# A change to a kernel

A Trainium2 kernel in raw Bass. Each change is traced through the code before it is run; then its result is given, and at the end why.

## The inputs

From the reference program:

~~~python
D_MODEL = 1024
BATCH = 1
SEQ = 256
DEPTH = 1
N_HEADS = 8
N_KV = 2
HEAD_DIM = 64
HPG = N_HEADS // N_KV
NSA_WIDTH = N_HEADS * HEAD_DIM
KV_WIDTH = N_KV * HEAD_DIM
ROPE_DIM = HEAD_DIM // 4
ROPE_THETA = 500000.0
CMP_BLOCK = 32
CMP_STRIDE = 16
SLC_BLOCK = 64
N_SLC = 16
WINDOW = 512
Q_BLOCK = 128
PHI_HIDDEN = 256
N_BRANCH = 3
LRU_WIDTH = D_MODEL
LRU_BLOCKS = 8
LRU_BD = LRU_WIDTH // LRU_BLOCKS
LRU_C = 8.0
CONV_W = 4
D_FF = 4 * D_MODEL
EPS = 1e-6
NEG = -1e30
FORCE_SCORE = 1e4
COL_WIDTHS = (NSA_WIDTH,) + (KV_WIDTH,) * 6 + (N_BRANCH * N_HEADS, LRU_WIDTH, LRU_WIDTH, 2 * D_MODEL)
IN_COLS = sum(COL_WIDTHS)
DEPTH_2 = 2
D_FF_2 = 2816
D_MIX = D_MODEL
N_KV_HEADS = 2
GROUP = N_HEADS // N_KV_HEADS
ATTN_W = N_HEADS * HEAD_DIM
KV_W = N_KV_HEADS * HEAD_DIM
CONV_CH = D_MIX - ATTN_W
CONV_WIDTH = 31
WINDOW_2 = 128
BLOCK = 128
ROT_DIM = HEAD_DIM // 4
PLE_DIM = 256
IN_W = ATTN_W + 2 * KV_W + 2 * CONV_CH
_drawn_inputs = setup_inputs
def setup_inputs(seed=0):
    out = dict(first_inputs(seed))
    for name, value in second_inputs(seed + 1).items():
        if name != "x":
            out[name + "_2"] = value
    return out
def setup_inputs(seed=0):
    import zlib
    import numpy as np
    out = dict(_drawn_inputs(seed))
    spreads = {}
    factors = {'norm1_w': 6.987,
     'q_norm_w': 8.0,
     'k_norm_w': 8.0,
     'phi_k_pos': 8.0,
     'phi_v_pos': 64.0,
     'conv_b': 3.979,
     'lru_ba': 22.187,
     'lru_bx': 8.0,
     'norm2_w': 3.159,
     'ffn1_norm_2': 8.0,
     'mix_norm_2': 3.561,
     'sinks_2': 44.008,
     'conv_ln_g_2': 37.936,
     'conv_ln_b_2': 43.544,
     'attn_out_norm_2': 46.048,
     'conv_out_norm_2': 48.432,
     'ffn2_norm_2': 8.0,
     'ple_norm_2': 59.728,
     'final_norm_2': 8.677,
     'conv_b_2': 8.0}
    for name, (base, spread) in spreads.items():
        noise = np.random.default_rng([zlib.crc32(name.encode()), seed]).standard_normal(out[name].shape)
        drawn = base * np.exp(spread * noise) if base else spread * noise
        out[name] = __import__('jax').numpy.asarray(drawn.astype(out[name].dtype))
    for name, factor in factors.items():
        out[name] = (out[name] * factor).astype(out[name].dtype)
    return out
~~~

## The kernel

This version passes the check below. Parts that the changes do not touch are left out, as marked.

~~~python
from contextlib import ExitStack
import numpy as np
import concourse.bass as bass
from concourse import mybir
F32 = mybir.dt.float32
F32R = mybir.dt.float32r
I32 = mybir.dt.int32
ALU = mybir.AluOpType
ACT = mybir.ActivationFunctionType
AX_X = mybir.AxisListType.X
P = 128
S = 256
TT = S // P
D = 1024
KD = D // P
COLS = 512
UNIT_K = 2
EPS = 1e-6
NEG = -1e30
HEADS, HD, KV = 8, 64, 2
PAIRS = HEADS // 2
# ... lines 22 to 24 left out
CMP_BLOCK, CMP_STRIDE = 32, 16
NCMP = (S - CMP_BLOCK) // CMP_STRIDE + 1
ROWS_C = KV * NCMP
KPHI = CMP_BLOCK * HD // P
PHI = 256
# ... lines 30 to 40 left out
QUAD = P // KC
PHI_PART = P // QUAD
# ... lines 43 to 48 left out
HALFW = COLS // 2
UPS = FF2 // HALFW
STAGE, SPLIT = 8, 4
# ... lines 52 to 56 left out
STATS = dict(rstd=0, attn=TT, ple=2 * TT, e=4 * TT, half=5 * TT, q=7 * TT, conv=8 * TT, warm=9 * TT, last=11 * TT)
C_STATS = 14 * TT
C_ID, C_EPS, C_M1, C_M2, C_ROPE, C_ROPEC, C_CMASK, C_ROWOK, C_INV, C_SEL, C_SELM, C_FOLD, C_END = np.cumsum(
    [0, P, 1, S, S, TT * 2 * ROT, 2 * ROT, TT * NCMP, TT, HALF, HEADS * NCMP, HEADS, QUAD]).tolist()
C_EARLY = C_M1
# ... lines 62 to 66 left out
    def slot(self, n):
        assert all(c % n == 0 for _, c in self.terms)
        return self.const % n
# ... lines 70 to 77 left out
def wait(eng, sem, count, times=1):
    v = count.value(times)
    if not isinstance(v, int) or v > 0:
        eng.wait_ge(sem, v)
# ... lines 82 to 91 left out
    def at(self, name, k=0, layer=None, step=None, per_step=0):
        n, looped = self.start[name]
        assert looped == (layer is not None), name
        return Count(n + k, [(layer, self.per_layer), (step, per_step)])
# ... lines 96 to 126 left out
RSTD = Plan([("norm1", 1), ("norm2", 1)], [("La_norm", 1), ("Lmix", 1), ("Lb_norm", 1)])
ROOTS = Plan([("norm1", 1), ("qk", 1), ("kc", 1), ("lru", 2), ("norm2", 1)],
             [("La_norm", 1), ("Lmix", 1), ("Lb_norm", 1), ("Lple", 1)])
HIDDEN = Plan([("ff", NF)], [("La_hid", UPS), ("Lb_hid", UPS)])
RESIDUAL = Plan([("o", 2), ("d", 3)], [("La_dn", 2), ("Lout_a", 2), ("Lout_c", 2), ("Lb_dn", 2), ("Lgate", 3)])
# ... lines 132 to 135 left out
GATE_TURN = {("i", 0): ("gi", 0), ("i", 1): ("gi", 1), ("r", 0): ("gr", 0), ("r", 1): ("gr", 1),
# ... lines 137 to 177 left out
def build(nc, a, consts, out, layers=LAYERS):
    ctx = ExitStack()
    with ctx:
        def sb(name, shape, dt=F32, stack=ctx):
            return stack.enter_context(nc.sbuf_tensor(name, shape, dt))
        def sem(name):
            return ctx.enter_context(nc.semaphore(name))
# ... lines 185 to 193 left out
        ct = sb("ct", [P, C_END])
        stat = sb("stat", [P, C_STATS])
# ... lines 196 to 202 left out
        ident, eps = ct[:, C_ID:C_ID + P], ct[:, C_EPS:C_EPS + 1]
        masks = sb("masks", [P, 2, S], F32R)
        ident_r = sb("ident_r", [P, P], F32R)
        at = SBUF_FIRST + free_at_start - nc.sbuf_bytes_remaining
# ... lines 207 to 209 left out
        w_hi = sb("w_hi", [P, SPLIT, UNIT_K, COLS], F32R)
        w_lo = sb("w_lo", [P, SPLIT, UNIT_K, COLS], F32R)
# ... lines 212 to 214 left out
        xs = sb("xs", [P, TT, D])
# ... lines 216 to 284 left out
        sig = sb("sig", [P, TT, COLS], stack=lay)
# ... lines 286 to 299 left out
        acc = [ctx.enter_context(nc.psum_tensor(f"acc{i}", [P, TT, COLS], F32)) for i in range(2)]
        turn = [ctx.enter_context(nc.psum_tensor(f"turn{i}", [P, 512], F32)) for i in range(2)]
        pair = ctx.enter_context(nc.psum_tensor("pair", [P, 2, 512], F32))
        score, outp = pair[:, 0, :], pair[:, 1, :]
        s_x = [sem(f"s_x{c}") for c in range(2)]
        s_ident = sem("s_ident")
# ... lines 306 to 316 left out
        lo_done = sem("lo_done")
# ... lines 318 to 326 left out
        s_rstd = sem("s_rstd")
# ... lines 328 to 330 left out
        s_sums, s_roots = sem("s_sums"), sem("s_roots")
        s_h = sem("s_h")
# ... lines 333 to 377 left out
        s_sigs = sem("s_sigs")
        s_last = sem("s_last")
        s_normed = sem("s_normed")
        s_result = [sem(f"s_result{t}") for t in range(3)]
        s_rows = sem("s_rows")
        s_out = sem("s_out")
# ... lines 384 to 405 left out
        def evacuated(eng, name, layer=None):
            n = CHUNKS.at(name, 0, layer)
            wait(eng, acc_free[n.slot(2)], n.lap(2) + 1)
# ... lines 409 to 416 left out
        def shifted_pairs(half, blocks, bank):
            for c in blocks:
                for k in range(2):
                    for i in range(2):
                        quad, at = 2 * k + i, TAPS2 - 1 - i
                        yield (u_t[quad * QUAD:(quad + 1) * QUAD, half * KC + c, at:at + S],
                               bank[c * QUAD:(c + 1) * QUAD, k * S:(k + 1) * S])
        block = ctx.enter_context(nc.Block())
        @block.sync
        def _(sp):
            def load(name, source, layer=None, step=None, per_step=0, k=0, units=None):
                for i in units if units is not None else range(N_UNITS[name]):
                    n = UNITS.at(name, i + k, layer, step, per_step)
                    t = tiles_of(name)
                    src = source(i * t, t)
                    if n.const >= STAGE:
                        wait(sp, lo_done, n + (1 - STAGE))
                    sp.dma_start(stage[:, n.slot(STAGE), 0:t, 0:width(name)],
                                 src).then_inc(landed[n.slot(STAGE)], 16)
            def vector_rows(dst, row, v, done):
                sp.dma_start(dst[row:row + v.shape[-1] // P, :], v.rearrange("(r p) -> r p", p=P)).then_inc(done, 16)
            def x_half(c):
                cols = slice(c * COLS, (c + 1) * COLS)
                sp.dma_start(h[:, :, cols], a["x"][0].rearrange("(t p) n -> p t n", p=P)[:, :, cols]).then_inc(s_x[c], 16)
            def plain(view, c0, w=COLS):
                return lambda k0, t: view[:, k0:k0 + t, c0:c0 + w]
            def of_layer(view, layer, c0, w=COLS, k_first=0):
                return lambda k0, t: view[bass.ds(layer, 1), :, k_first + k0:k_first + k0 + t, c0:c0 + w].rearrange(
# ... lines 445 to 451 stand in the diff
            from_in("ks", range(1, U))
            from_in("q")
            sp.dma_start(ct[:, C_EARLY:], consts[:, C_EARLY:]).then_inc(s_table, 16)
            for l in range(LAYERS):
                for name, v in [("ffn1", "ffn1_norm_2"), ("mix", "mix_norm_2"), ("ffn2", "ffn2_norm_2"),
                                ("attn", "attn_out_norm_2"), ("conv", "conv_out_norm_2"), ("conv_b", "conv_b_2"),
                                ("ln_g", "conv_ln_g_2"), ("ln_b", "conv_ln_b_2")]:
                    vector_rows(raw2, l * NV2 + V2[name], a[v][l], s_vecs2)
            sp.dma_start(sinks[:, :, :], a["sinks_2"].partition_broadcast(P)).then_inc(s_vecs2, 16)
            for t in range(TT):
                sp.dma_start(pos_i[:, t:t + 1], a["positions_2"][0, t * P:(t + 1) * P].unsqueeze(1)).then_inc(s_vecs2, 16)
# ... lines 463 to 466 left out
            with sp.Fori(0, NF // 2) as j:
# ... lines 468 to 472 left out
            def swiglu_loads(f, layer):
                load(f"L{f}_up0", of_layer(up2[f], layer, 0), layer)
                with sp.Fori(0, (UPS - 1) // 2) as j:
# ... lines 476 to 481 left out
            for layer in range(layers):
                swiglu_loads("a", layer)
                load("Lq", lambda k0, t: win2_flat[:, bass.ds(layer * KD + k0, t), 0:COLS], layer)
                for name in ["Lkv", "Lcg", "Lca"]:
                    load(name, of_layer(win2, layer, L_COL[name], width(name)), layer)
                for c in range(2):
                    load(f"Lple{c}", of_layer(wple, layer, c * COLS), layer)
                for part in range(2):
                    for c in range(2):
                        load(f"Lout_{'ac'[part]}{c}", of_layer(wout2, layer, c * COLS, k_first=4 * part), layer)
# ... lines 492 to 501 stand in the diff
            wait(pool, unit_used, Count(N_UNITS["ks"]))
            pool.dma_start(q_norm[:, :], a["q_norm_w"][0].partition_broadcast(P)).then_inc(s_small, 16)
            pool.dma_start(k_norms[:, :, :], a["k_norm_w"][0].partition_broadcast(P)).then_inc(s_small, 16)
            for i in range(2):
                w = a[["lru_wa", "lru_wx"][i]][0]
                pool.dma_start(w_gates[:, i, :, :], w.rearrange("n d e -> d n e")).then_inc(s_small, 16)
                w = a[["phi_k_w2", "phi_v_w2"][i]][0]
                pool.dma_start(w_phi2[:, i, :, :], w.rearrange("(k p) d -> p k d", p=P)).then_inc(s_small, 16)
            pool.memset(kb[:, :, :, :], 0.0).then_inc(s_zero, 1)
            for r in range(PHI_ROUNDS):
                i, part = divmod(r, PHI_ROUNDS // 2)
                if r == 3:
                    wait(pool, s_sums, ROOTS.at("qk", 1))
# ... lines 515 to 518 left out
            wait(pool, s_rstd, RSTD.at("norm2", 1))
            for l in range(LAYERS):
                pool.dma_start(rawt[:, l, :], a["conv_w_2"][l].rearrange("j (r p) -> (j r) p", p=P)).then_inc(s_raw, 16)
            wait(pool, s_h, RESIDUAL.at("d", 3))
            p_rows = a["p_2"].rearrange("l o (t p) n -> p (l o t) n", p=P)
            for layer in range(layers):
# ... lines 525 to 533 left out
            pool.wait_ge(s_emb, layers)
            pool.dma_start(gn[:, :], a["final_norm_2"].partition_broadcast(P)).then_inc(s_late, 16)
            pool.wait_ge(s_late, 16 * (layers + 1))
            pool.wait_ge(s_zero, 3)
        @block.scalar
        def _(act):
            def split(name, layer=None, step=None, per_step=0, k=0, units=None):
                for i in units if units is not None else range(N_UNITS[name]):
                    n = UNITS.at(name, i + k, layer, step, per_step)
                    wait(act, landed[n.slot(STAGE)], n.lap(STAGE) + 1, 16)
                    if n.const >= SPLIT:
                        wait(act, unit_used, n + (1 - SPLIT))
                    t, w = tiles_of(name), width(name)
                    act.activation(w_hi[:, n.slot(SPLIT), 0:t, 0:w], stage[:, n.slot(STAGE), 0:t, 0:w],
                                   ACT.Copy).then_inc(hi_done, 1)
# ... lines 549 to 551 left out
            def half_squares(c):
                cols, at = slice(c * COLS, (c + 1) * COLS), STATS["half"] + c * TT
# ... lines 554 to 569 left out
            def rms_boundary(last, norm, dst, gain, first, residual, layer=None, done=0):
# ... lines 571 to 576 left out
                wait(act, s_h, RESIDUAL.at(residual, 1, layer))
# ... lines 578 to 583 left out
                wait(act, s_h, RESIDUAL.at(residual, 2, layer))
# ... lines 585 to 590 left out
            def root(dst, name, scale=1.0, bias=None, layer=None, k=0):
                n = ROOTS.at(name, k + 1, layer)
                wait(act, s_sums, n)
                act.activation(dst, dst, ACT.Sqrt, bias=0.0 if bias is None else bias, scale=scale).then_inc(s_roots, 1)
            def turned_hi(dst, name, k, gain=None, layer=None, step=None, per_step=0, at=None):
                n = TURNS.at(name, k, layer, step, per_step)
                wait(act, turn_done, n + 1)
                bank = turn[n.slot(2)][:, :].rearrange("p (k s) -> p k s", k=2)
                at = 2 * k if at is None else at
                if gain is None:
                    act.activation(dst[:, bass.ds(at, 2), :], bank, ACT.Copy).then_inc(turn_hi, 1)
                else:
                    for i in range(2):
                        ins = act.activation(dst[:, at + i, :], bank[:, i, :], ACT.Copy, scale=gain[:, at + i:at + i + 1])
                    ins.then_inc(turn_hi, 1)
            def turned_copy(dst, name, k, layer=None):
                n = TURNS.at(name, k, layer)
                wait(act, turn_done, n + 1)
                act.activation(dst, turn[n.slot(2)][:, :].rearrange("p (k s) -> p k s", k=2),
                               ACT.Copy).then_inc(turn_free[n.slot(2)], 1)
            def joint_exps(name, m, s, exps, neg, sums, layer=None, sink=None):
# ... lines 612 to 616 left out
                for k in range(heads_in):
                    ins = act.activation(exps[:, s, k * w:(k + 1) * w], pair[:, k // per, k % per * w:(k % per + 1) * w],
                                         ACT.Exp, bias=neg[:, s, k:k + 1], accum_out=sums[:, s, k:k + 1])
                ins.then_inc(score_free, 1)
            def joint_exps_t(name, m, s, probs, layer=None):
                for i in range(2):
                    n = TURNS.at(f"{name}{m}t", i, layer)
                    wait(act, turn_done, n + 1)
                    act.activation(probs[:, s, i * COLS:(i + 1) * COLS], turn[n.slot(2)][:, :],
# ... lines 626 to 631 stand in the diff
                vector_rows(raw1, V1[name], v, s_const)
            act.dma_start(raw1[V1["conv_w"]:V1["conv_w"] + TAPS1 * KD, :],
                          a["conv_w"][0].rearrange("j (r p) -> (j r) p", p=P)).then_inc(s_const, 16)
            act.dma_start(raw1[V1["ba"]:V1["ba"] + KD, :], a["lru_ba"][0]).then_inc(s_const, 16)
            act.dma_start(raw1[V1["bx"]:V1["bx"] + KD, :], a["lru_bx"][0]).then_inc(s_const, 16)
            for name in ["k", "v"]:
                act.dma_start(raw1[V1["pos_" + name]:V1["pos_" + name] + KPHI, :],
                              a[f"phi_{name}_pos"][0].rearrange("(j l) d -> j (l d)", l=2)).then_inc(s_const, 16)
            act.wait_ge(s_ident, 16)
            act.activation(ident_r[:, :], ident, ACT.Copy)
# ... lines 642 to 653 left out
            root(stat[:, 0:TT], "norm1", bias=eps)
# ... lines 655 to 658 left out
            for i, at in enumerate([C_M1, C_M2]):
                ins = act.activation(masks[:, i, :], ct[:, at:at + S], ACT.Copy)
            ins.then_inc(s_masks, 1)
            def heads(b, lo, hi):
                return lambda t: acc[b][:, t, lo:hi].rearrange("p (n d) -> p n d", d=HD)
            b = chunk_done("ks")
            act.wait_ge(s_rstd, 1)
# ... lines 666 to 668 left out
            rows_scaled(lambda t: vv[:, t, 0, :], lambda t: acc[b][:, t, 3 * P:], ACT.Copy).then_inc(acc_free[b], 1)
            split("kw")
            b = chunk_done("q")
            rows_scaled(lambda t: qk[:, t, 0:HEADS, :], heads(b, 0, COLS), ACT.Copy).then_inc(acc_free[b], 1)
            for k in range(2):
                n = TURNS.at("z", k)
                wait(act, turn_done, n + 1)
                bank = turn[n.slot(2)][:, :].rearrange("p (k s) -> p k s", k=2)
                act.activation(z[0:HD, 2 * k:2 * k + 2, :], bank[0:HD, :, :], ACT.Copy)
                act.activation(z[HD:P, 2 * k:2 * k + 2, 0:S - 1], bank[HD:P, :, 1:S],
                               ACT.Copy).then_inc(turn_free[n.slot(2)], 1)
            def lru_rows(name, c):
                b = chunk_done(f"{name}{c}")
                rows_scaled(lambda t: gy[:, t, c * COLS:(c + 1) * COLS], lambda t: acc[b][:, t, :],
                            ACT.Copy).then_inc(acc_free[b], 1)
            def xr_in(k):
                turned_copy(x_rt[:, 2 * k:2 * k + 2, TAPS1 - 1:], f"xr{k // 2}", k % 2)
            def lru_gate(which, k):
                n = TURNS.at(*GATE_TURN[which, k])
                dst, bias = (lru_r, "ba") if which == "r" else (lru_i, "bx")
                wait(act, turn_done, n + 1)
                for m in range(2):
                    f = 2 * k + m
                    ins = act.activation(dst[:, f, :], turn[n.slot(2)][:, m * S:(m + 1) * S], ACT.Sigmoid,
                                         bias=vec1[:, V1[bias] + f:V1[bias] + f + 1])
# ... lines 694 to 696 left out
            def tanh_half(i):
# ... lines 698 to 701 left out
                else:
                    wait(act, s_sums, ROOTS.at("lru", 1))
# ... lines 704 to 711 left out
            def yr_gelu(c):
                evacuated(act, f"yr{c}")
                cols = gy[:, :, c * COLS:(c + 1) * COLS]
                act.activation(cols, cols, ACT.Gelu_apprx_tanh).then_inc(s_gelu, 1)
            def gate_rows(c):
# ... lines 717 to 719 left out
                elif c == 2:
                    wait(act, s_sums, ROOTS.at("lru", 2))
                rows_scaled(lambda t: gate[:, c, t, :], lambda t: acc[b][:, t, :], ACT.Copy).then_inc(acc_free[b], 1)
            def gate_sigmoid(c):
                evacuated(act, f"gm{c}")
                act.activation(gate[:, c, :, :], gate[:, c, :, :], ACT.Sigmoid).then_inc(s_gsig, 1)
            def out_round(k):
                turn_read(act, "yr", k)
                act.activation(lru_hi[:, 2 * k:2 * k + 2, :], xc[:, 2 * k:2 * k + 2, :], ACT.Copy).then_inc(s_lruhi, 1)
# ... lines 729 to 732 left out
            rows_scaled(lambda t: gsig[:, t, :, :], lambda t: acc[b][:, t, 2 * P:W_KW].rearrange("p (b n) -> p b n", b=3),
                        ACT.Copy).then_inc(acc_free[b], 1)
# ... lines 735 to 751 left out
            act.activation(ghid[:, :], score, ACT.Copy).then_inc(score_free, 1)
# ... lines 753 to 915 left out
            def embedding_squares(c):
                evacuated(act, f"Lple{c}", layer)
                for t in range(TT):
                    act.activation(hid2[:, t, :, :].rearrange("p t n -> p (t n)"), e_ple[:, t, c * COLS:(c + 1) * COLS],
                                   ACT.Square, scale=1.0 / D ** 0.5,
                                   accum_out=stat[:, STATS["ple"] + c * TT + t:STATS["ple"] + c * TT + t + 1]).then_inc(s_ple, 1)
            def warm(i):
                return stat[:, STATS["warm"] + i:STATS["warm"] + i + 1]
            for layer in range(layers):
# ... lines 925 to 929 left out
                wait(act, s_h, RESIDUAL.at("La_dn", 0, layer))
# ... lines 931 to 937 left out
                rows_scaled(lambda t: qk2[:, t, 0:HEADS, :], heads(bq, 0, COLS), ACT.Copy, "q").then_inc(acc_free[bq], 1)
                split("Lcg", layer, units=range(3))
                bk = chunk_done("Lkv", layer)
                wait(act, s_rstd, RSTD.at("Lmix", 1, layer))
                rows_scaled(lambda t: qk2[:, t, HEADS:HEADS + KV, :], heads(bk, 0, P), ACT.Copy).then_inc(s_krows, 1)
                for k in range(2):
                    turned_copy(qt2[:, 2 * k:2 * k + 2, :], "Lq", k, layer)
                rows_scaled(lambda t: vv2[:, t, :], lambda t: acc[bk][:, t, P:2 * P], ACT.Copy).then_inc(acc_free[bk], 1)
# ... lines 946 to 959 left out
                rows_scaled(lambda t: sig[:, t, :], lambda t: acc[b][:, t, :], ACT.Sigmoid).then_inc(acc_free[b], 1)
# ... lines 961 to 983 left out
                for r in range(2):
                    ins = act.activation(y[:, r, :], pair[:, 0, r * S:(r + 1) * S], ACT.Identity,
                                         bias=vec2[:, layer, V2["conv_b"] + r:V2["conv_b"] + r + 1])
# ... lines 987 to 993 left out
                act.activation(rows, rows, ACT.Sqrt, bias=eps).then_inc(s_rattn, 1)
# ... lines 995 to 998 left out
                act.activation(sig[:, 0, 0:S], score[:, 0:S], ACT.Sqrt, bias=eps).then_inc(score_free, 1)
                act.activation(warm(2), eps, ACT.Silu)
                split("Lout_c0", layer, units=[1])
                def silu_rows(n):
                    wait(act, s_yn, Count(n // 2 + 1, [(layer, 2)]))
                    act.activation(y[:, n, :], y[:, n, :], ACT.Silu, scale=vec2[:, layer, V2["ln_g"] + n:V2["ln_g"] + n + 1],
                                   bias=vec2[:, layer, V2["ln_b"] + n:V2["ln_b"] + n + 1]).then_inc(s_silu, 1)
                def rows_hi(n):
                    wait(act, s_silu, Count(n + 1, [(layer, KC)]))
                    act.activation(x_hi[:, 4 + n, :], y[:, n, :], ACT.Copy,
                                   scale=vec2[:, layer, V2["conv"] + n:V2["conv"] + n + 1]).then_inc(s_convhi, 1)
# ... lines 1010 to 1020 left out
                act.activation(warm(3), eps, ACT.Sqrt)
                wait(act, score_done, SCORES.at("Lsum", 3, layer))
                act.activation(stat[:, STATS["conv"]:STATS["conv"] + TT], score[:, 0:TT], ACT.Sqrt,
                               bias=eps).then_inc(score_free, 1)
                split("Lout_c1", layer, units=[1])
                embedding_squares(1)
                rms_boundary("Lout_c1", "Lb_norm", x2_hi, vec2[:, layer, V2["ffn2"]:V2["ffn2"] + KD], "Lb_up0", "Lout_c", layer, 2)
                root(stat[:, STATS["e"]:STATS["e"] + TT], "Lple", bias=eps, layer=layer)
                swiglu("b", raw_boundary, layer)
                split("Lgate1", layer, units=range(3))
                act.activation(warm(0), eps, ACT.Sigmoid)
                if layer + 1 == layers:
                    split("Lgate1", layer, units=[3])
                b = chunk_done("Lgate0", layer)
                act.activation(sig[:, :, :], acc[b][:, :, :], ACT.Sigmoid).then_inc(s_sigs, 1)
                if layer + 1 < layers:
                    split("Lgate1", layer, units=[3])
                if layer + 1 < layers:
                    split("La_up0", layer + 1, units=[0])
                wait(act, s_h, RESIDUAL.at("Lgate", 1, layer))
                if layer + 1 < layers:
                    half_squares(0)
                else:
                    last_squares(slice(0, COLS), 0)
                if layer + 1 < layers:
# ... lines 1046 to 1048 left out
                if layer + 1 < layers:
                    b = chunk_done("Lgate1", layer)
                    for q in range(2):
                        cols = slice(q * HALFW, (q + 1) * HALFW)
                        act.activation(sig[:, :, cols], acc[b][:, :, cols], ACT.Sigmoid).then_inc(s_sigs, 1)
            b = CHUNKS.at("Lgate1", 0, layers - 1).slot(2)
            act.wait_ge(s_rows, 1)
# ... lines 1056 to 1077 stand in the diff
            link, note, after = chain.link, chain.note, chain.after
            def split(name, layer=None, step=None, per_step=0, k=0, units=None):
                for i in units if units is not None else range(N_UNITS[name]):
                    n = UNITS.at(name, i + k, layer, step, per_step)
                    wait(dve, hi_done, n + 1)
                    t, w = tiles_of(name), width(name)
                    dve.tensor_tensor(w_lo[:, n.slot(SPLIT), 0:t, 0:w], stage[:, n.slot(STAGE), 0:t, 0:w],
                                      w_hi[:, n.slot(SPLIT), 0:t, 0:w].bitcast(F32), ALU.subtract).then_inc(lo_done, 1)
# ... lines 1086 to 1088 left out
            def rooted(ins, name, layer=None):
                ins.then_inc(s_sums, 1)
                wait(dve, s_roots, ROOTS.at(name, 1, layer))
            def row_factors(name, layer=None):
                wait(dve, s_squares, RSTD.at(name, 1, layer))
                at = STATS["half"]
                rooted(dve.tensor_tensor(stat[:, 0:TT], stat[:, at:at + TT], stat[:, at + TT:at + 2 * TT], ALU.add),
                       name, layer)
                dve.reciprocal(stat[:, 0:TT], stat[:, 0:TT]).then_inc(s_rstd, 1)
                wait(dve, s_rstd, RSTD.at(name, 1, layer))
            def rms_boundary(parts, norm, hi, lo, gain, first, layer=None, at=None, before=lambda: None, done=0):
                n_last, a = N_UNITS[parts[1]], min(3, N_UNITS[parts[1]] // 2)
                scale = 0.5 if "dn" in parts[1] else 1.0
                if at is not None:
                    scale = stat[:, STATS[at]:STATS[at] + TT]
                split(parts[1], layer, units=range(min(n_last, 3)))
                before()
                add_residual(parts[0], 0, scale, layer)
                split(parts[1], layer, units=range(3, min(n_last, a + 3)))
                early = 1 if n_last < SPLIT else 0
# ... lines 1109 to 1119 left out
            def turned_lo(hi, lo, name, k, gain=None, layer=None, step=None, per_step=0, at=None):
                n = TURNS.at(name, k, layer, step, per_step)
                wait(dve, turn_hi, HI_TURNS.at(name, k + 1, layer, step, per_step))
                bank = turn[n.slot(2)][:, :].rearrange("p (k s) -> p k s", k=2)
# ... lines 1124 to 1136 left out
            def add_residual(name, c, scale, layer=None):
# ... lines 1138 to 1147 left out
                dve.sem_inc(s_h, 1)
# ... lines 1149 to 1191 left out
            def mixed_in(name, m):
                n = TURNS.at(f"{name}{m}v")
                wait(dve, turn_done, n + 1)
                if m == 0:
                    dst, src = mixt[:, :, 0:P], turn[n.slot(2)][:, :].rearrange("p (n q) -> p n q", q=P)
                else:
                    dst = mixt[:, 2 * (m - 1):2 * m, P:S]
                    src = turn[n.slot(2)][:, 0:2 * P].rearrange("p (n q) -> p n q", q=P)
# ... lines 1200 to 1204 left out
            def joint_output(name, m, s, factors, mixed, i=None, layer=None, tmp=None):
                n = TURNS.at(f"{name}{m}v", i or 0, layer)
                wait(dve, turn_done, n + 1)
                bank = turn[n.slot(2)][:, 0:PAIRS * HD]
# ... lines 1209 to 1256 left out
            def zj_sum(i):
                turn_read(dve, "z", i)
                zi = z[:, 2 * i:2 * i + 2, :]
                src = bass.AP(zi.tensor, zi.offset, [zi.ap[0], [2, KPHI], [S, KV], [CMP_STRIDE, NCMP]])
# ... lines 1261 to 1605 left out
            for q in range(2):
                cols = slice(q * HALFW, (q + 1) * HALFW)
# ... lines 1608 to 1611 left out
            for layer in range(layers):
# ... lines 1613 to 1757 left out
                def embedding_normed(i):
                    if i in (U, U + 3):
                        c = int(i > U)
                        cols = slice(c * COLS, (c + 1) * COLS)
# ... lines 1762 to 1784 left out
                def gated_residual(cols, k, rows=slice(0, TT)):
                    wait(dve, s_sigs, Count(k + 1, [(layer, 3)]))
                    here = slice(cols.start % COLS, cols.start % COLS + cols.stop - cols.start)
                    link(dve.tensor_tensor(sig[:, rows, here], sig[:, rows, here], e_ple[:, rows, cols], ALU.mult))
                    dve.tensor_tensor(h[:, rows, cols], h[:, rows, cols], sig[:, rows, here], ALU.add).then_inc(s_h, 1)
                def normed(cols, rows=slice(0, TT)):
                    n = rows.stop - rows.start
                    return dve.tensor_tensor(xs[:, rows, cols], h[:, rows, cols],
                                             gn[:, cols].unsqueeze(1).to_broadcast([P, n, cols.stop - cols.start]),
                                             ALU.mult)
                if layer + 1 == layers:
                    split("Lgate1", layer, units=[3])
                gated_residual(slice(0, COLS), 0)
                dve.sem_inc(acc_free[CHUNKS.at("Lgate0", 0, layer).slot(2)], 1)
                if layer + 1 < layers:
                    split("Lgate1", layer, units=[3])
                if layer + 1 < layers:
# ... lines 1802 to 1804 left out
                else:
                    wait(dve, s_h, RESIDUAL.at("Lgate", 1, layer))
                    dve.wait_ge(s_late, 16 * (layers + 1))
                    normed(slice(0, COLS)).then_inc(s_normed, 1)
                if layer + 1 < layers:
                    for q in range(2):
                        gated_residual(slice(COLS + q * HALFW, COLS + (q + 1) * HALFW), 1 + q)
                    wait(dve, s_h, RESIDUAL.at("Lgate", 3, layer))
                    dve.sem_inc(acc_free[CHUNKS.at("Lgate1", 0, layer).slot(2)], 1)
            at = STATS["last"]
            parts = stat[:, at:at + 3 * TT].rearrange("p (k t) -> p t k", t=TT)
            top, low = slice(0, 1), slice(1, 2)
            gated_residual(slice(COLS, D), 1, top)
            wait(dve, s_h, RESIDUAL.at("Lgate", 2, layers - 1))
            normed(slice(COLS, D), top).then_inc(s_normed, 1)
            dve.wait_ge(s_last, 2)
            dve.tensor_reduce(stat[:, 0:1], parts[:, 0:1, 0:2], AX_X, ALU.add).then_inc(s_sums, 1)
# ... lines 1822 to 1841 stand in the diff
                      units=None):
                c = CHUNKS.at(name, k, layer, step, 2) if bank is None else None
                w, tiles = width(name), tiles_of(name)
                if bank is None and c.const >= 2 and (units is None or 0 in units):
                    wait(pe, acc_free[c.slot(2)], c.lap(2))
                last = N_UNITS[name] * tiles - 1
                for i in range(N_UNITS[name]) if units is None else units:
                    n = UNITS.at(name, i + k * N_UNITS[name], layer, step, 2 * N_UNITS[name])
                    wait(pe, lo_done, n + 1)
                    for q in range(tiles):
                        kt = i * tiles + q
                        ready(kt)
                        wh, wl = w_hi[:, n.slot(SPLIT), q, 0:w], w_lo[:, n.slot(SPLIT), q, 0:w]
                        for t in range(TT if bank is None else 1):
                            if bank is None:
                                dst = acc[c.slot(2)][:, t, 0:w]
                                xh, xl = hi[:, kt, t * P:(t + 1) * P], lo[:, kt, t * P:(t + 1) * P]
                            else:
                                dst, xh, xl = bank, hi[:, kt, :], lo[:, kt, :]
                            pe.matmul(dst, xh, wh, start=kt == 0, stop=False)
                            pe.matmul(dst, xh, wl, start=False, stop=False)
                            mm = pe.matmul(dst, xl, wh, start=False, stop=kt == last)
                    mm.then_inc(unit_used, 1)
            def turned(name, k, pieces, layer=None, step=None, per_step=0):
# ... lines 1866 to 1869 left out
                for src in pieces:
                    rows_in, cols_in = src.shape
                    mm = pe.transpose(turn[n.slot(2)][0:cols_in, at:at + rows_in], src, ident[0:rows_in, 0:rows_in])
                    at += rows_in
                mm.then_inc(turn_done, 1)
            def pieces(src, k):
# ... lines 1876 to 1881 left out
            def joint_scores(name, m, q, keys, kbase, mask, layer=None):
# ... lines 1883 to 1888 left out
                for k in range(per):
                    g, a = (k // 2, k % 2) if m == 0 else (m - 1, k)
                    for i in range(2):
                        half = slice(i * HD, (i + 1) * HD)
                        mm = pe.matmul(pair[:, i, k * w:(k + 1) * w], q[half, 2 * g + a, t * P:(t + 1) * P],
                                       keys[half, kbase + g, 0:w], start=False, stop=k == per - 1)
                mm.then_inc(score_done, 1)
# ... lines 1896 to 1902 left out
            def joint_values(name, m, s, probs, v, i=None, layer=None):
# ... lines 1904 to 1908 left out
                for k in range(PAIRS):
                    g = k // 2 if m == 0 else m - 1
                    for x in range(tiles):
                        at = ((i * PAIRS + k) if m == 0 else 2 * k + x) * P
                        mm = pe.matmul(turn[n.slot(2)][:, k * HD:(k + 1) * HD], probs[:, s, at:at + P],
                                       v(x, g), start=x == 0, stop=x == tiles - 1)
                mm.then_inc(turn_done, 1)
# ... lines 1916 to 1918 left out
            pe.wait_ge(s_ident, 16)
# ... lines 1920 to 1944 left out
            def phi_round(r):
                i, part = divmod(r, PHI_ROUNDS // 2)
                pe.wait_ge(phi_landed[r % len(phi_w)], 16 * (r // len(phi_w) + 1))
                for g in range(PHI_PART):
                    mm = pe.matmul(score[g * QUAD:(g + 1) * QUAD, i * PHI:(i + 1) * PHI], zj[:, i, part * PHI_PART + g, :],
                                   phi_w[r % len(phi_w)][:, g, :], start=part == 0, stop=part == PHI_ROUNDS // 2 - 1)
                mm.then_inc(s_phi_used, 1)
# ... lines 1952 to 1957 left out
            def lru_gate(which, k):
                bank = next_turn(*GATE_TURN[which, k])
                pe.wait_ge(s_xc, k // 2 + 1)
                for m in range(2):
                    f = 2 * k + m
                    mm = pe.matmul(bank[:, m * S:(m + 1) * S], w_gates[:, 0 if which == "r" else 1, f, :], xc[:, f, :],
                                   start=True, stop=True)
                mm.then_inc(turn_done, 1)
# ... lines 1966 to 1971 left out
            def values_of(name, m, s):
# ... lines 1973 to 1975 left out
                for x in range(2):
                    g = x if m == 0 else m - 1
                    for i in range(2):
                        by_tile = p_t[:, s, i * COLS:(i + 1) * COLS].rearrange("p (a x q) -> p a x q", a=2, x=2)
                        src = by_tile[:, x, :, :] if m == 0 else by_tile[:, :, x, :]
                        at = x * 2 * P if m == 0 else 0
                        mm = pe.matmul(turn[n.slot(2)][i * HD:(i + 1) * HD, at:at + 2 * P],
# ... lines 1983 to 2016 left out
            bank = next_turn("hid")
            for i in range(4):
                mm = pe.matmul(bank[:, i * QUAD:(i + 1) * QUAD], ghid[:, i * P:(i + 1) * P], ct[:, C_FOLD:C_FOLD + QUAD],
# ... lines 2020 to 2024 left out
            bank = next_turn("kvc")
            for i in range(2):
                for m in range(2):
                    mm = pe.matmul(bank[0:ROWS_C, i * HD:(i + 1) * HD], ghid_t[:, 2 * i + m, :], w_phi2[:, i, m, :],
# ... lines 2029 to 2046 left out
            bank = next_turn("cmps")
            for t in range(TT):
                for p in range(PAIRS):
                    at = t * HEADS * NCMP + p * 2 * NCMP
                    mm = pe.matmul(bank[:, at:at + 2 * NCMP], q_t[:, p, t * P:(t + 1) * P],
# ... lines 2052 to 2077 left out
            for k in range(2):
                bank = next_turn("cmp", k)
                for i in range(2):
                    mm = pe.matmul(bank[:, i * S:(i + 1) * S], vb[:, 4 * k + 2 * i:4 * k + 2 * i + 2, :].rearrange("p h d -> p (h d)"),
# ... lines 2082 to 2154 left out
            def last_ff(kt):
# ... lines 2156 to 2160 left out
                elif kt == 5 * UNIT_K:
# ... lines 2162 to 2164 left out
                    for l in range(LAYERS):
                        mm = pe.matmul(score[:, l * P:(l + 1) * P], rawt[:, l, :], ident[0:rows_t, :], start=True, stop=True)
# ... lines 2167 to 2177 left out
            def norm_rest(residual, layer):
                def ready(kt):
                    if kt in (3, 4):
                        wait(pe, s_h, residual + (kt - 4))
# ... lines 2182 to 2210 left out
            for layer in range(layers):
# ... lines 2212 to 2220 left out
                def conv_round(half, weights, src, first, last):
                    for c in range(KC):
                        for k in range(2):
                            rows_in, n = slice(2 * k * QUAD, 2 * (k + 1) * QUAD), half * KC + c
                            mm = pe.matmul(pair[c * QUAD:(c + 1) * QUAD, k, half * S:(half + 1) * S], weights(rows_in, n),
                                           src(rows_in, n), start=first, stop=last)
                    return mm
                def conv():
                    for half in range(2):
# ... lines 2230 to 2237 left out
                        mm = conv_round(half, lambda rows_in, n: quad_ident[rows_in, :],
                                        lambda rows_in, n: y_late[rows_in, n, :], False, True)
                    mm.then_inc(s_conv, 1)
# ... lines 2241 to 2282 left out
                def feature_means(i):
                    free(SCORES, score_free, "Lsum", i, layer)
                    for half in range(2):
                        wait(pe, s_group_sum, Count(2 * i + half + 1, [(layer, 6)]))
                        mm = pe.matmul(score[:, 0:S], mean, group_sums[:, half, :], start=half == 0, stop=half == 1)
                    mm.then_inc(score_done, 1)
# ... lines 2289 to 2295 left out
                def row_means(kt):
                    wait(pe, s_convlo, Count(kt + 1, [(layer, KC)]))
                    if kt == 3:
                        wait(pe, s_group_sum, Count(6, [(layer, 6)]))
                        free(SCORES, score_free, "Lsum", 2, layer)
                        for t in range(TT):
                            for half in range(2):
                                mm = pe.matmul(score[:, t:t + 1], group_sums[:, half, t * P:(t + 1) * P], mean[:, 0:1],
                                               start=half == 0, stop=half == 1)
                        mm.then_inc(score_done, 1)
                chunk("Lout_c0", x_hi[:, 4:, :], x_lo[:, 4:, :], layer, ready=row_means)
                chunk("Lout_c1", x_hi[:, 4:, :], x_lo[:, 4:, :], layer, ready=first_half("Lb_norm", "Lout_c", "Lout_c1", layer))
                swiglu("b", layer, second_half("Lb_norm", "Lout_c", layer),
                       first_half("Lraw", "Lb_dn", "Lb_dn1", layer))
                chunk("Lgate0", x_hi, x_lo, layer, ready=second_half("Lraw", "Lb_dn", layer))
                if layer + 1 < layers:
                    chunk("Lgate1", x_hi, x_lo, layer, ready=lambda kt: norm_first(
# ... lines 2313 to 2327 stand in the diff
    from concourse.bass_utils import run_bass_kernel_spmd
    nc = bacc.Bacc("TRN2", target_bir_lowering=False, num_devices=1)
    arrays, aps = {}, {}
    for name, value in inputs.items():
        if name.endswith("w_gate_up_2"):
            value = np.asarray(value).reshape(LAYERS, D, 2, UPS, HALFW).transpose(0, 1, 3, 2, 4).reshape(value.shape)
        arrays[f"in_{name}"] = np.ascontiguousarray(value)
    arrays["in_tables"] = constants()
    for name, value in arrays.items():
        aps[name[3:]] = nc.dram_tensor(name, value.shape, mybir.dt.from_np(value.dtype), kind="ExternalInput").ap()
    out = nc.dram_tensor("out", (1, S, D), F32, kind="ExternalOutput").ap()
    build(nc, aps, aps.pop("tables"), out)
    return run_bass_kernel_spmd(nc, [arrays], core_ids=[0]).results[0]["out"]
~~~

## The check

Each version is built for the chip and then run in the instruction-level simulator with its race detector on. The run must end, and the outputs must be finite and agree with the reference within bounds. A version can fail by a data race, a semaphore race, a deadlock, NaN or inf, wrong values, a read of memory that it has not written, or a refusal by the build. The simulator fills memory that was never written with NaN and refuses most reads of bytes that still belong to an earlier tile.

## Change 1, to the kernel above

~~~diff
--- before.py
+++ after.py
@@ -445,7 +445,6 @@
                     "o p k n -> (o p) k n")
             def from_in(name, units=None):
                 load(name, plain(win1, FIRST_COL[name], width(name)), units=units)
-            sp.dma_start(ct[:, 0:C_EARLY], consts[:, 0:C_EARLY]).then_inc(s_ident, 16)
             x_half(0)
             from_in("ks", [0])
             x_half(1)
@@ -492,10 +491,9 @@
                 swiglu_loads("b", layer)
                 for c in range(2):
                     load(f"Lgate{c}", of_layer(wpleg, layer, c * COLS), layer)
-            sp.wait_ge(s_result[0], 1)
-            sp.dma_start(out[0, 0:P, :], xs[:, 0, :]).then_inc(s_out, 16)
-            sp.wait_ge(s_result[1], 1)
-            sp.dma_start(out[0, P:2 * P, COLS:], xs[:, 1, COLS:]).then_inc(s_out, 16)
+            for k, cols in [(1, slice(COLS, D)), (2, slice(0, COLS))]:
+                sp.wait_ge(s_result[k], 1)
+                sp.dma_start(out[0, P:2 * P, cols], xs[:, 1, cols]).then_inc(s_out, 16)
             sp.wait_ge(s_out, 16 * 3)
         @block.gpsimd
         def _(pool):
@@ -626,6 +624,7 @@
                                    ACT.Copy).then_inc(turn_free[n.slot(2)], 1)
             def vector_rows(dst, row, v, done):
                 act.dma_start(dst[row:row + v.shape[-1] // P, :], v.rearrange("(r p) -> r p", p=P)).then_inc(done, 16)
+            act.dma_start(ct[:, 0:C_EARLY], consts[:, 0:C_EARLY]).then_inc(s_ident, 16)
             vector_rows(raw1, V1["norm1"], a["norm1_w"][0], s_norm)
             for name, v in [("norm2", a["norm2_w"][0]), ("conv_b", a["conv_b"][0]),
                             ("lam", a["lru_lambda"][0])]:
@@ -1056,22 +1055,22 @@
             act.activation(sig[:, 0, :], acc[b][:, 0, :], ACT.Sigmoid).then_inc(s_sigs, 1)
             wait(act, s_h, RESIDUAL.at("Lgate", 2, layers - 1))
             last_squares(slice(COLS, D), 1, [0])
-            act.wait_ge(s_rows, 2)
             for q in range(2):
+                act.wait_ge(s_rows, 2 + q)
                 cols = slice(q * HALFW, (q + 1) * HALFW)
                 act.activation(sig[:, 1, cols], acc[b][:, 1, cols], ACT.Sigmoid).then_inc(s_sigs, 1)
-            wait(act, s_sums, ROOTS.at("Lple", 2, layers - 1))
-            act.activation(stat[:, 0:1], stat[:, 0:1], ACT.Sqrt, bias=eps).then_inc(s_roots, 1)
-            for q in range(2):
+                if q == 1:
+                    wait(act, s_sums, ROOTS.at("Lple", 2, layers - 1))
+                    act.activation(stat[:, 0:1], stat[:, 0:1], ACT.Sqrt, bias=eps).then_inc(s_roots, 1)
                 wait(act, s_h, RESIDUAL.at("Lgate", 3 + q, layers - 1))
                 last_squares(slice(COLS + q * HALFW, COLS + (q + 1) * HALFW), 1 + q, [1])
             wait(act, s_sums, ROOTS.at("Lple", 3, layers - 1))
             act.activation(stat[:, 1:2], stat[:, 1:2], ACT.Sqrt, bias=eps).then_inc(s_roots, 1)
-            wait(act, s_rstd, RSTD.at("Lb_norm", 3, layers - 1))
-            act.wait_ge(s_normed, 3)
-            act.activation(xs[:, 1, 0:COLS], xs[:, 1, 0:COLS], ACT.Copy, scale=stat[:, 1:2]).then_inc(s_result[2], 1)
-            act.wait_ge(s_result[2], 1)
-            act.dma_start(out[0, P:2 * P, 0:COLS], xs[:, 1, 0:COLS]).then_inc(s_out, 16)
+            wait(act, s_rstd, RSTD.at("Lb_norm", 2, layers - 1))
+            act.wait_ge(s_normed, 2)
+            act.activation(xs[:, 0, :], xs[:, 0, :], ACT.Copy, scale=stat[:, 0:1]).then_inc(s_result[0], 1)
+            act.wait_ge(s_result[0], 1)
+            act.dma_start(out[0, 0:P, :], xs[:, 0, :]).then_inc(s_out, 16)
         @block.vector
         def _(dve):
             chain = Chain(dve, dve_chain)
@@ -1822,20 +1821,19 @@
             quarters = [slice(COLS + q * HALFW, COLS + (q + 1) * HALFW) for q in range(2)]
             for q in range(2):
                 gated_residual(quarters[q], 2 + q, low)
-            wait(dve, s_h, RESIDUAL.at("Lgate", 4, layers - 1))
-            for q in range(2):
+                if q == 1:
+                    wait(dve, s_roots, ROOTS.at("Lple", 2, layers - 1))
+                    dve.reciprocal(stat[:, 0:1], stat[:, 0:1]).then_inc(s_rstd, 1)
+                wait(dve, s_h, RESIDUAL.at("Lgate", 3 + q, layers - 1))
                 normed(quarters[q], low).then_inc(s_normed, 1)
-            wait(dve, s_roots, ROOTS.at("Lple", 2, layers - 1))
-            dve.reciprocal(stat[:, 0:1], stat[:, 0:1]).then_inc(s_rstd, 1)
-            wait(dve, s_rstd, RSTD.at("Lb_norm", 2, layers - 1))
-            dve.tensor_scalar(xs[:, 0, :], xs[:, 0, :], stat[:, 0:1], None, ALU.mult).then_inc(s_result[0], 1)
             dve.wait_ge(s_last, 4)
             dve.tensor_reduce(stat[:, 1:2], parts[:, 1:2, :], AX_X, ALU.add).then_inc(s_sums, 1)
             wait(dve, s_roots, ROOTS.at("Lple", 3, layers - 1))
             dve.reciprocal(stat[:, 1:2], stat[:, 1:2]).then_inc(s_rstd, 1)
             wait(dve, s_rstd, RSTD.at("Lb_norm", 3, layers - 1))
             dve.wait_ge(s_normed, 4)
-            dve.tensor_scalar(xs[:, 1, COLS:], xs[:, 1, COLS:], stat[:, 1:2], None, ALU.mult).then_inc(s_result[1], 1)
+            for k, cols in [(1, slice(COLS, D)), (2, slice(0, COLS))]:
+                dve.tensor_scalar(xs[:, 1, cols], xs[:, 1, cols], stat[:, 1:2], None, ALU.mult).then_inc(s_result[k], 1)
         @block.tensor
         def _(pe):
             def chunk(name, hi, lo, layer=None, step=None, k=0, ready=lambda kt: None, bank=None,
@@ -2313,15 +2311,15 @@
                         kt, KD // 2, RESIDUAL.at("Lgate", 1, layer), layer + 1))
             c = CHUNKS.at("Lgate1", 0, layers - 1)
             wait(pe, acc_free[c.slot(2)], c.lap(2))
-            for t in range(TT):
+            for t, cols in [(0, slice(0, COLS)), (1, slice(0, HALFW)), (1, slice(HALFW, COLS))]:
                 for kt in range(KD):
                     n = UNITS.at("Lgate1", kt // UNIT_K, layers - 1)
                     wait(pe, lo_done, n + 1)
-                    wh, wl = w_hi[:, n.slot(SPLIT), kt % UNIT_K, :], w_lo[:, n.slot(SPLIT), kt % UNIT_K, :]
+                    wh, wl = w_hi[:, n.slot(SPLIT), kt % UNIT_K, cols], w_lo[:, n.slot(SPLIT), kt % UNIT_K, cols]
                     xh, xl = x_hi[:, kt, t * P:(t + 1) * P], x_lo[:, kt, t * P:(t + 1) * P]
-                    pe.matmul(acc[c.slot(2)][:, t, :], xh, wh, start=kt == 0, stop=False)
-                    pe.matmul(acc[c.slot(2)][:, t, :], xh, wl, start=False, stop=False)
-                    mm = pe.matmul(acc[c.slot(2)][:, t, :], xl, wh, start=False, stop=kt == KD - 1)
+                    pe.matmul(acc[c.slot(2)][:, t, cols], xh, wh, start=kt == 0, stop=False)
+                    pe.matmul(acc[c.slot(2)][:, t, cols], xh, wl, start=False, stop=False)
+                    mm = pe.matmul(acc[c.slot(2)][:, t, cols], xl, wh, start=False, stop=kt == KD - 1)
                 mm.then_inc(s_rows, 1)
 def kernel(**inputs):
     from concourse import bacc
~~~

### Trace

1. Hunks in order.
 - (a) SP loses the `ct[:, 0:C_EARLY]` load that increments `s_ident`.
 - (b) SP's tail now stores only row tile 1, in two column halves, after `s_result[1]` and `s_result[2]`.
 - (c) ACT issues the `ct` early load, incrementing `s_ident` by 16.
 - (d) ACT's tail waits `s_rows` 2 then 3, one per half-width sigmoid of `acc[b][:, 1, cols]`. The row-0 root moves inside q == 1. ACT now scales `xs[:, 0, :]`, increments `s_result[0]` and stores tile 0.
 - (e) DVE interleaves the residual quarters with `normed`, moves the row-0 reciprocal inside q == 1, and scales both halves of `xs[:, 1, :]`.
 - (f) PE splits row tile 1 of the last gate into two column groups, 0:256 and 256:512, so `s_rows` reaches 3.

2. Hunks (a) and (c): does anyone use `ct` before the load lands? The printed readers wait: PE has `pe.wait_ge(s_ident, 16)`, and ACT has `act.wait_ge(s_ident, 16)` before `act.activation(ident_r[:, :], ident, ACT.Copy)`. The DMA is issued earlier on ACT's own stream than that wait, so ACT does not block itself. The target is 16 and there is one increment of 16, as before. The bytes 0:C_EARLY and the later C_EARLY: load are disjoint. Closed by the unchanged `s_ident` count.

3. Hunk (b) with the end of (d): `s_out` gets two SP stores and one ACT store, 16 each. SP waits `16 * 3` = 48, the full sum, so sharing the semaphore is harmless. Output regions: rows 0:128 all columns (ACT), rows 128:256 columns 512:1024 and 0:512 (SP). These cover the output once. ACT's store follows `act.wait_ge(s_result[0], 1)`, whose increment is on the scaling activation; that is a completion wait, not mere issue order. Settled.

4. Does the new interleaving deadlock? Lgate residual counts are 1 after the first half, 2 after the top, and 3 and 4 after the quarters.
 - ACT, q=0: `s_rows` 2, sigmoid (sigs 3), s_h 3, squares.
 - ACT, q=1: `s_rows` 3, sigmoid (sigs 4), wait `s_sums` Lple 2, sqrt, s_h 4, squares.
 - DVE: the top residual gives s_h 2; `dve.wait_ge(s_last, 2)`; the reduce gives `s_sums` 2. q=0: sigs 3, s_h 3, normed (s_normed 3). q=1: sigs 4, s_h 4, then wait `s_roots` Lple 2.
 
 ACT's sqrt needs only `s_sums` 2, which DVE issued before q=0, so it is reached. DVE then does the reciprocal (`s_rstd` Lb_norm 2), s_h 4 and normed (s_normed 4). ACT's s_h 4 was already given. `s_last` 4 follows from both of ACT's squares (the body of `last_squares` is left out). `s_sums` 3, `s_roots` 3 and `s_rstd` 3 follow. PE waits on none of these in its last loop beyond `acc_free` and `lo_done`. No cycle.

5. Does ACT read `xs[:, 0, :]` and `stat[:, 0:1]` too early? The left half of row 0 is written at s_normed 1 and the right half at 2; ACT waits `s_normed` 2. The reciprocal is Lb_norm 2, and ACT waits exactly that. DVE later writes only `stat[:, 1:2]` and `xs[:, 1, ...]`, which are disjoint. DVE's scaling of tile 1 follows `s_normed` 4 and `s_rstd` Lb_norm 3, both on its own completed instructions. DVE's reciprocal of `stat[:, 0:1]` follows ACT's sqrt through `s_roots`. These accesses are ordered.

6. Hunk (f), arithmetic. Group 2 (t=1, 0:256) starts with `start=kt == 0` and ends at kt=7. Group 3 (t=1, 256:512) then starts in the same bank. Does its start damage group 2? The Trainium skill's PSUM page says the first-matmul flag clears the written-bits over the whole 2 KiB bank but not the data. Group 2 is finished by then and nothing accumulates onto it again, so the values survive. Inside group 3, the later matmuls accumulate where kt=0 set the bits. Weight slots: Lgate1 has KD/UNIT_K = 4 units and SPLIT = 4, so all four stay resident while three groups read them; no later unit is loaded after the last layer. The weight operands of groups 2 and 3 are 128 x 256, legal.

7. Hunk (f) against (d): are PE and ACT kept apart in that bank? `acc` is `[P, TT, COLS]` F32, so `acc[b][:, 1, :]` is 512 * 4 = 2048 bytes per partition, one whole bank. Columns 0:256 are its first 1 KiB and columns 256:512 its second, over the same 128 partitions and so the same four quadrants.

 PE's sequence is: group 1 in bank t=0, `s_rows` 1; group 2 in bank t=1, `s_rows` 2; then at once group 3, kt 0 to 7, three matmuls each, 24 writes into bank t=1, `s_rows` 3. Between groups 2 and 3 PE has only `wait(pe, lo_done, n + 1)`, already satisfied by group 1.

 ACT at q=0 does `act.wait_ge(s_rows, 2)` and then `act.activation(sig[:, 1, cols], acc[b][:, 1, cols], ACT.Sigmoid)` with cols 0:256. That wait is met at the end of group 2, exactly when group 3 starts.

8. Might something else hold ACT until group 3 ends? Before q=0, ACT waits `s_h` Lgate 2 and does `last_squares` on row 0. Those depend on `s_rows` 1, ACT's own sigmoid and DVE, none of which waits for `s_rows` 3. They may delay ACT, but they order nothing against group 3. In the other direction, no PE instruction in group 3 waits for `s_sigs`. So the read at q=0 and the 24 writes of group 3 are unordered in one bank.

9. Do disjoint columns excuse this? The PSUM page of the Trainium skill says that a TensorE write and a ScalarE read on one bank and quadrant collide even at disjoint columns, with an error raised and wrong data read. The guard has to be per bank, not per address. Before the change, PE wrote bank t=1 whole, `s_rows` 2 followed all of it, and ACT's row-0 sigmoid overlapped only the other bank. The old `act.wait_ge(s_rows, 2)` therefore ordered everything; the new value 2 does not. At q=1 the wait is 3, after PE's last write, so that read is safe.

10. Weighing: the only fault found is the q=0 sigmoid reading bank t=1 while PE's third group writes its other half. No deadlock, wrong count or uninitialised read appears in the printed lines. The race detector should meet this as an unordered access pair in a PSUM bank. The remaining doubt is whether it judges by bank or by bytes; by bytes alone the columns are disjoint and the version would pass. The forecast is a PSUM bank conflict, reported as a data race.

Verdict before the run: it fails with a data race (chance of passing: 14 in 100).

### Result

The version failed with a data race.

~~~text
PsumBankConflict: PSUM bank conflict (core 0): Activation READ(acc0) and the earlier PE WRITE(acc0) both use PSUM bank 1, partitions 0-31, and nothing orders them: the earlier instruction is PE instruction #6935 and engine Activation is only synchronized with PE instructions through #6913.
Prior Instruction I-11896 :  PE Matmult wait:S[lo_done]>=464 out=[dt.float32@acc0_set+768:[[1024, 128], [1, 256]]] in=[dt.float32r@w_hi_set+3840:[[4096, 128], [1, 256]], dt.float32r@x_hi_set+1920:[[2048, 128], [1, 128]]] start_tensor_calc=False stop_tensor_calc=False tile_size=(128, 128) tile_position=(0, 0) 
Current Instruction I-3191 : ACT Activation wait:S[s_rows]>=2 out=[dt.float32@sig_set+512:[[1024, 128], [1, 256]]] in=[dt.float32@acc0_set+512:[[1024, 128], [1, 256]], 0, 1, 0] func=ActivationFunctionType.Sigmoid  update:S[s_sigs]++1
~~~

## Trying a fix

Steps 7 to 9 found it: I-3191 reads `acc0_set+512` after `s_rows` 2, while I-11896 writes `acc0_set+768`, both in bank 1. PE's third group needs another bank. The accumulator `Lgate0` used supplies one after its `acc_free` wait, preserving the early half-read.

~~~diff
--- before.py
+++ after.py
@@ -1059,5 +1059,5 @@
                 act.wait_ge(s_rows, 2 + q)
                 cols = slice(q * HALFW, (q + 1) * HALFW)
-                act.activation(sig[:, 1, cols], acc[b][:, 1, cols], ACT.Sigmoid).then_inc(s_sigs, 1)
+                act.activation(sig[:, 1, cols], acc[(b + q) % 2][:, 1, cols], ACT.Sigmoid).then_inc(s_sigs, 1)
                 if q == 1:
                     wait(act, s_sums, ROOTS.at("Lple", 2, layers - 1))
@@ -2310,7 +2310,7 @@
                     chunk("Lgate1", x_hi, x_lo, layer, ready=lambda kt: norm_first(
                         kt, KD // 2, RESIDUAL.at("Lgate", 1, layer), layer + 1))
-            c = CHUNKS.at("Lgate1", 0, layers - 1)
-            wait(pe, acc_free[c.slot(2)], c.lap(2))
-            for t, cols in [(0, slice(0, COLS)), (1, slice(0, HALFW)), (1, slice(HALFW, COLS))]:
+            for t, cols, k in [(0, slice(0, COLS), 0), (1, slice(0, HALFW), 0), (1, slice(HALFW, COLS), 1)]:
+                c = CHUNKS.at("Lgate1", k, layers - 1)
+                wait(pe, acc_free[c.slot(2)], c.lap(2))
                 for kt in range(KD):
                     n = UNITS.at("Lgate1", kt // UNIT_K, layers - 1)
~~~

Group 3 writes the other accumulator, and ACT reads it after `s_rows` 3, so the q=0 read shares no bank with it. The added `acc_free` wait needs DVE's release of `Lgate0`, which depends on nothing from group 3. The risk is the left-out `lap` arithmetic: offset 1 should demand exactly that release. A hidden fault in the reordered tail or in `last_squares` also remains possible. A pass is likely. Chance of passing: 87 in 100.

The patched version passed the check.

The run confirms that the patched version passes in the simulator; it was not run on a chip. The patch cures the fault and keeps the early read. Group 3 gives up its start independent of `Lgate0`'s release. "needs another bank" is too strong: `act.wait_ge(s_rows, 3)` at q=0 would order the read too, losing that overlap. The chunk numbering and `lap` behind the new wait are left out; the try flagged only `lap`.

## Why change 1 failed

The rule that decides the case comes from the Trainium skill's PSUM page and agrees with the message: two engines on one bank and quadrant at the same time collide even at disjoint columns. Before the change, `s_rows` 2 came after every write to row tile 1, so `act.wait_ge(s_rows, 2)` protected the whole bank. If the two overlap in time, a chip raises the error and the read can return wrong data (not run).

The trace in hindsight. The forecast was right. Steps 7 to 9 decided it: "exactly when group 3 starts", and the page's rule that columns do not excuse a shared bank. Their counts of 24 writes, 2048 bytes and `s_rows` 1, 2, 3 hold. The result settles step 10's doubt "whether it judges by bank or by bytes": the message names bank 1 although the two ranges, from +512 and from +768, are disjoint. Step 2 rests on printed readers only, and step 4 on `last_squares`, whose body is left out. The message tests neither; the patched version's pass shows no further fault there in the simulator.

To carry over. When a matmul output that filled one PSUM bank is split into column groups signalled separately, check whether the reader freed by an early group shares a bank and quadrant with any later group whose writes nothing orders against the read. Disjoint columns do not separate them.
